# A change to a kernel

A Trainium2 kernel in raw Bass. Each change is traced through the code before it is run; then its result is given, and at the end why.

## The inputs

From the reference program:

~~~python
D_MODEL = 2048
BATCH = 1
SEQ = 512
DEPTH = 1
N_MIXERS = 4
N_SWA = (DEPTH + 3) // N_MIXERS
N_RWKV = (DEPTH + 2) // N_MIXERS
N_MLSTM = (DEPTH + 1) // N_MIXERS
N_FOX = DEPTH // N_MIXERS
SWA_HEAD_DIM = 64
SWA_HEADS = D_MODEL // SWA_HEAD_DIM
SWA_KV_HEADS = SWA_HEADS // 8
SWA_GROUP = SWA_HEADS // SWA_KV_HEADS
SWA_WIDTH = SWA_HEADS * SWA_HEAD_DIM
SWA_KV_WIDTH = SWA_KV_HEADS * SWA_HEAD_DIM
SWA_IN = 2 * SWA_WIDTH + 2 * SWA_KV_WIDTH
SWA_WINDOW = 128
SWA_BLOCK = 128
REL_BUCKETS = 32
REL_MAX_DIST = 128
RWKV_HEAD_DIM = 64
RWKV_HEADS = D_MODEL // RWKV_HEAD_DIM
RWKV_DECAY_LORA = 96
RWKV_AAA_LORA = 96
RWKV_N_MIX = 6
MLSTM_HEADS = 8
MLSTM_V_DIM = D_MODEL // MLSTM_HEADS
MLSTM_QK_DIM = MLSTM_V_DIM // 2
MLSTM_QK_WIDTH = MLSTM_HEADS * MLSTM_QK_DIM
MLSTM_V_WIDTH = MLSTM_HEADS * MLSTM_V_DIM
MLSTM_IN = 2 * MLSTM_QK_WIDTH + 3 * MLSTM_V_WIDTH + 2 * MLSTM_HEADS
MLSTM_CHUNK = 128
FOX_HEAD_DIM = 64
FOX_HEADS = D_MODEL // FOX_HEAD_DIM
FOX_BLOCK = 128
def setup_inputs(seed=0):
    out = dict(first_inputs(seed))
    for name, value in second_inputs(seed + 1).items():
        if name != "x":
            out[name + "_2"] = value
    return out
def setup_inputs(seed=0):
    import zlib
    import numpy as np
    out = dict(_drawn_inputs(seed))
    spreads = {}
    factors = {'swa_norm': 4.766,
     'swa_q_gain': 8.0,
     'swa_k_gain': 8.0,
     'swa_sinks': 8.0,
     'attn_norm_w_2': 4.489,
     'diff_subln_w_2': 7.967,
     'mla_q_norm_w_2': 8.0,
     'mla_kv_norm_w_2': 8.0,
     'final_norm_w_2': 2.865}
    for name, (base, spread) in spreads.items():
        noise = np.random.default_rng([zlib.crc32(name.encode()), seed]).standard_normal(out[name].shape)
        drawn = base * np.exp(spread * noise) if base else spread * noise
        out[name] = __import__('jax').numpy.asarray(drawn.astype(out[name].dtype))
    for name, factor in factors.items():
        out[name] = (out[name] * factor).astype(out[name].dtype)
    return out
~~~

## The kernel

This version passes the check below. Parts that the changes do not touch are left out, as marked.

~~~python
from contextlib import ExitStack
import math
import numpy as np
import concourse.bass as bass
from concourse import mybir
F32 = mybir.dt.float32
F32R = mybir.dt.float32r
ALU = mybir.AluOpType
ACT = mybir.ActivationFunctionType
AX = mybir.AxisListType
P = 128
D = 2048
S = 512
NT = S // P
KC = D // P
CW = 512
EPS = 1e-6
AHEAD = 3
WARM = 7
HD = 64
KVH = 4
GROUP = 8
SUM_QUARTERS = {4: (1, 0), 5: (1, 1), 6: (1, 2), 8: (1, 3), 12: (1, 7), 13: (1, 8), 20: (1, 11), 23: (1, 14),
                25: (2, 0), 26: (2, 1), 27: (2, 2), 28: (2, 3), 36: (2, 7), 37: (2, 8), 40: (2, 11), 43: (2, 14)}
SKEW = 32
# ... lines 26 to 33 stand in the diff
KEYS = S + META
HEADS = 8
QKD = 64
# ... lines 37 to 53 left out
NTH = {"out1": 0, "k": 1, "v": 2, "out2": 3}
# ... lines 55 to 57 left out
for slot, of in enumerate((("k", 0), ("out1", 0), ("k", 1), ("k", 2), ("out1", 1), ("out1", 2), ("out1", 3), ("k", 3),
                           *(("v", i) for i in range(4)), *(("out2", i) for i in range(4)))):
    SUM_SLOT[of] = slot
SIGNED_AT, META_UNITS = 4 * KC + 1, 104
# ... lines 62 to 68 left out
def alibi_distance():
    q = np.arange(P)[:, None]
    tiles = []
    for j in range(NT):
        rel = P * j + q - np.arange((j + 1) * P)[None, :]
# ... lines 74 to 88 left out
def t5_onehot():
# ... lines 90 to 94 left out
    marks = np.zeros((33, BIAS_W), np.float32)
    marks[bucket[inside], np.nonzero(inside)[0]] = 1.0
    marks[32, ~inside] = 1.0
    return marks
def build(nc, a, out):
    with ExitStack() as ctx:
# ... lines 101 to 111 left out
        def over(name, shape, offset, dt=F32):
            return place(name, shape, dt, offset)[0]
        def sem(name):
            return ctx.enter_context(nc.semaphore(name))
        setA_hi, SETA = place("setA_hi", [P, KC, S], F32R)
        setA_lo = sb("setA_lo", [P, KC, S], F32R)
# ... lines 118 to 123 stand in the diff
        kT_hi = over("kT_hi", [P, S], B_HI + 24576, F32R)
        k_twice = over("k_twice", [P, NT, 2, HD], B_HI + 26624)
        kT_lo = over("kT_lo", [P, S], B_HI + 26624, F32R)
        sm = over("sm", [P, 2, 2, 256], B_HI + 28672)
        w_raw = sb("w_raw", [P, 2, 4, CW])
        w_hi = sb("w_hi", [P, 4, CW], F32R)
        w_lo = sb("w_lo", [P, 4, CW], F32R)
        stage, STAGE = place("stage", [P, NT, CW])
        work, WORK = place("work", [P, NT, CW])
        x_in = over("x_in", [P, NT, CW], WORK)
        qT_b = over("qT_b", [P, GROUP // 2, S], WORK, F32R)
        ident = sb("ident", [P, P])
        gain_in = sb("gain_in", [P, KC])
        gain_qk = over("gain_qk", [P, 2, HD], B_LO + 4096)
        sinks = sb("sinks", [P, KVH * GROUP])
        sink_g = sb("sink_g", [P, GROUP])
        rel = over("rel", [33, KVH * GROUP], B_LO + 5120)
        marks = over("marks", [33, BIAS_W], B_LO)
        bias_row = over("bias_row", [KVH * GROUP, BIAS_W], B_LO + 2048)
        half = sb("half", [P, 32])
        warmed = sb("warmed", [P, 1])
        ss_x = sb("ss_x", [P, NT])
        r_x = sb("r_x", [P, NT])
        ss_q = sb("ss_q", [P, 32])
        r_q = sb("r_q", [P, 32])
# ... lines 149 to 157 left out
        gain_2 = sb("gain_2", [P, KC])
        kn, MISC = place("kn", [P, NT, KVH, HD])
        v_nat = sb("v_nat", [P, NT, KVH, HD])
        vg = sb("vg", [P, NT, HD])
        p_w, P_W = place("p_w", [P, 2, 2, 256])
        pT = sb("pT", [P, 2, 4, P])
        mask, MASK = place("mask", [P, KEYS])
        meta_nat = over("meta_nat", [2 * META, D], SETA + 24576)
        meta_sq = over("meta_sq", [2 * META, D], SETA + 57344)
        xr = over("xr", [P, 2, NT, CW], MISC)
        sm2 = over("sm2", [P, 2, KEYS], MISC)
        p2 = over("p2", [P, 2, 2, KEYS], MISC + 4224)
# ... lines 170 to 201 left out
        metaT = sb("metaT", [P, META_UNITS, META], F32R)
# ... lines 203 to 216 left out
        meta_f = over("meta_f", [P, KC, META], MISC + 16384)
# ... lines 218 to 261 left out
        acc = [ctx.enter_context(nc.psum_tensor(f"acc{t}", [P, CW], F32)) for t in range(NT)]
        sc2 = ctx.enter_context(nc.psum_tensor("sc2", [P, 2 * CW], F32))
        sc = [sc2[:, 0:CW], sc2[:, CW:2 * CW]]
        turn = [ctx.enter_context(nc.psum_tensor(f"turn{t}", [P, CW], F32)) for t in range(2)]
        o_ps = turn[1]
        turn_pair, sc_pair = [turn[0][:], turn[1][:]], sc
# ... lines 268 to 270 left out
        qa_d = nc.dram_tensor("qa_d", (S, HEADS * VD), F32).ap()
        qb_d = nc.dram_tensor("qb_d", (S, HEADS * QB), F32).ap()
        kvb_d = nc.dram_tensor("kvb_d", (KEYS, D), F32).ap()
# ... lines 274 to 286 stand in the diff
        s_bias = sem("s_bias")
        s_var, s_root = sem("s_var"), sem("s_root")
        s_qsq, s_qvar, s_qsqrt = sem("s_qsq"), sem("s_qvar"), sem("s_qsqrt")
# ... lines 290 to 294 left out
        s_tr, s_pT, s_pv, s_o = sem("s_tr"), sem("s_pT"), sem("s_pv"), sem("s_o")
        s_silu, s_og = sem("s_silu"), sem("s_og")
        s_xin, s_x1, s_x1d, s_x1back = sem("s_xin"), sem("s_x1"), sem("s_x1d"), sem("s_x1back")
# ... lines 298 to 304 stand in the diff
        s_st, s_gld, s_zero = sem("s_st"), sem("s_gld"), sem("s_zero")
        s_lam, s_alibi, s_fin_w, s_x1in, s_h2, s_fin = (sem("s_" + n) for n in ("lam", "alibi", "fin_w", "x1in", "h2", "fin"))
        s_qp_hi = sem("s_qp_hi")
# ... lines 308 to 313 left out
        s_block, s_sum2, s_sum3, s_sum4 = (sem(f"s_{n}") for n in ("block", "sum2", "sum3", "sum4"))
# ... lines 315 to 317 left out
        s_lastacc, s_p1, s_x1pair, s_comb = sem("s_lastacc"), sem("s_p1"), sem("s_x1pair"), sem("s_comb")
        class Attend:
            def __init__(self, kind):
# ... lines 321 to 324 left out
                self.ld_qk = [sem(f"s_{kind}_ld_qk{i}") for i in range(2)]
                self.ld_v = [sem(f"s_{kind}_ld_v{i}") for i in range(2)]
                self.full, self.free, self.score, self.m, self.p, self.pv, self.o, self.pT, self.pTm = (
                    sem(f"s_{kind}_{n}") for n in ("full", "free", "score", "m", "p", "pv", "o", "pT", "pTm"))
# ... lines 329 to 338 left out
        x2 = a["x"]
# ... lines 340 to 343 left out
        lows, raws, tiles = [0, 0], [0, 0], [0] * 8
        single = set()
        def load(which, n, singly=False):
# ... lines 347 to 379 left out
        F_LAST = B[35]
# ... lines 381 to 392 left out
        def wait_low(eng, f):
            if kind[f] == SPLIT:
                eng.wait_ge(s_lo, 8 + number[f] + 1)
            elif kind[f] == SUMMED:
                eng.wait_ge(s_wlo, number[f] + 1)
            else:
                eng.wait_ge(s_lastlo, number[f] + 1)
        def w_at(f):
            n = f - F_LAST
            if n < 0 or EARLY_WL <= n < EARLY_WL + 4:
                return w_hi[:, f % 4], w_lo[:, f % 4]
            if n < EARLY_WL:
                return wl_hi[:, n], wl_lo[:, n]
            return we_hi[:, n - 12], we_lo[:, n - 12]
# ... lines 407 to 431 left out
        def stage_of(m, cols=CW):
# ... lines 433 to 442 left out
        def _(sp):
            w_in = a["swa_w_in"].rearrange("(q k p) c -> p q k c", p=P, k=4)
            w_out = a["swa_w_out"].rearrange("(q k p) c -> p q k c", p=P, k=4)
            w_out2 = a["w_out"].rearrange("(q k p) c -> p q k c", p=P, k=4)
            def small(dst, src):
                sp.dma_start(dst, src).then_inc(s_small, 16)
            group = [0]
            def next_slot():
                g = group[0]
                group[0] += 1
                free_slot(sp, g)
                return loads[g][0]
            def load_chunk(w, col, quads=(0, 1, 2, 3)):
                for rows in quads:
                    slot = next_slot()
                    sp.dma_start(w_raw[:, slot], w[:, rows, :, col:col + CW]).then_inc(s_raw[slot], 16)
            def load_tile(f, src):
                slot, i, _ = raw_at[f]
                free_tile(sp, f)
                sp.dma_start(w_raw[:, slot, i], src).then_inc(s_tile[4 * slot + i], 16)
            def load_pair(c, w):
                rows, col = w.rearrange("(k p) c -> k p c", p=P), PAIR_COL[c]
                w_a, w_b = rows[:, :, col:col + CW], rows[:, :, col + CW:col + 2 * CW]
                def sums_there(m):
                    if m % 2 == 0:
                        sp.wait_ge(s_sum2, 32 * (SUM_SLOT[c, m // 2] + 1))
                        sp.wait_ge(s_sum4, 16 * (SUM_SLOT[c, m // 2] + 1))
# ... lines 470 to 488 left out
                for m in range(8):
                    load_tile(B[c] + FIRST + 3 * m, w_a[H2[c][m]])
                    load_tile(B[c] + FIRST + 3 * m + 1, sum_d[c][m, :, 3])
                    load_tile(B[c] + FIRST + 3 * m + 2, w_b[H2[c][m]])
                    if c == "out2" and m >= 4:
# ... lines 494 to 511 stand in the diff
            small(gain_qk[:, 0], a["swa_q_gain"].partition_broadcast(P))
            small(gain_qk[:, 1], a["swa_k_gain"].partition_broadcast(P))
            for i in range(4):
                load_chunk(w_in, i * CW)
            for i in range(4):
                load_chunk(w_in, i * CW + 2560)
            small(gain_2[:], a["attn_norm_w"])
            load_chunk(w_out, 0)
# ... lines 520 to 523 left out
            load_chunk(w_out, 3 * CW, quads=(1, 2, 3))
            for dst, name in ((gain_cq, "mla_q_norm_w"), (gain_ckv, "mla_kv_norm_w"), (cos, "cos"), (sin, "sin"),
                              (cos_m, "cos_m"), (sin_m, "sin_m"), (slopes, "slopes")):
                sp.dma_start(dst[:] if name not in ("cos", "sin") else dst[:].rearrange("p t d -> p (t d)"),
                             a[name]).then_inc(s_small2, 16)
            sp.dma_start(subln[:], a["diff_subln_w"].partition_broadcast(P)).then_inc(s_small2, 16)
            sp.wait_ge(s_row_d, 16)
            sp.dma_start(mask[:], a["mask"]).then_inc(s_small2, 16)
# ... lines 532 to 541 left out
            for j in range(1, 3):
                slot = next_slot()
                sp.dma_start(w_raw[:, slot], w_uq[:, :, j * CW:(j + 1) * CW]).then_inc(s_raw[slot], 16)
            for j in range(2):
                slot = next_slot()
                sp.dma_start(w_raw[:, slot, 0:2], w_ukv[:, :, 2 * j * CW:(2 * j + 1) * CW]).then_inc(s_raw[slot], 16)
                sp.dma_start(w_raw[:, slot, 2:4], w_ukv[:, :, (2 * j + 1) * CW:(2 * j + 2) * CW]).then_inc(s_raw_2nd[j], 16)
# ... lines 549 to 557 left out
            for t in range(NT):
                rows = out[t * P:(t + 1) * P, :].rearrange("p (c w) -> p c w", c=4)
                first = 0 if t < NT - 1 else 2
                sp.wait_ge(s_fin, 2 * t + 1)
                sp.dma_start(rows[:, first:3], h2[:, first:3, t]).then_inc(s_out, 16)
                sp.wait_ge(s_fin, 2 * t + 2)
                sp.dma_start(rows[:, 3], h2_last[:, t]).then_inc(s_out, 16)
            sp.wait_ge(s_out, 16 * (2 * NT + 1))
        @block.tensor
        def _(pe):
            mm = nc.tensor.matmul
            def project(c, k, t, hi, lo, cols=CW, K=KC, kc=None):
# ... lines 570 to 572 left out
                if k == 0 and c == 12:
                    if t >= 2:
                        pe.wait_ge(s_dif, t - 1)
                    else:
                        pe.wait_ge(s_comb, t + 5)
                elif k == 0 and c == 19:
                    if t < 2:
                        pe.wait_ge(s_comb, 8 * NTH["v"] + 7 + t)
                    elif t == 2:
                        pe.wait_ge(s_mevac, 4)
                elif k == 0:
                    pe.wait_ge(s_evac, 4 * E[c] + (t + 2) % 4 + 1 if c == 13 else 4 * E[c] + t + 1)
                rows = slice(t * P, (t + 1) * P)
                kc = k if kc is None else kc
                wh, wl = (w[:, 0:cols] for w in w_at(n))
# ... lines 588 to 594 left out
            def project_meta(m, k, lhs, cols=CW, K=KC, slot=None):
# ... lines 596 to 598 left out
                mm(dst, lhs, w_hi[:, slot, 0:cols], start=(k == 0), stop=False)
                last = mm(dst, lhs, w_lo[:, slot, 0:cols], start=False, stop=(k == K - 1))
                if k == K - 1:
                    last.then_inc(s_meta, 1)
            def turn4(b, bank, tiles):
                pe.wait_ge(s_turn_lo, b + 1)
                for t, tile in enumerate(tiles):
                    last = nc.tensor.transpose(turn[bank][:, t * P:(t + 1) * P], tile, ident[:])
# ... lines 607 to 612 stand in the diff
            pe.sem_inc(DIFF.pv, EARLY)
            pe.wait_ge(s_ident, 2)
# ... lines 615 to 635 stand in the diff
                for t in range(NT):
                    project(0, k, t, setA_hi, setA_lo)
            pe.wait_ge(s_rel, 1)
            pe.wait_ge(s_small, 80)
            mm(sc[0][0:32, 0:BIAS_W], rel[:], marks[:], start=True, stop=True).then_inc(s_row_ps, 1)
            for k in range(KC):
                for t in range(NT):
                    project(1, k, t, setA_hi, setA_lo)
# ... lines 644 to 653 left out
            def scores(g, u):
# ... lines 655 to 657 left out
                pe.wait_ge(s_m, g * UNITS + u + EARLY)
# ... lines 659 to 719 left out
            def product(c, p, i, hi, lo, dst, start, stop):
                wh, wl = w_at(B[c] + p)
# ... lines 722 to 728 left out
            def project_pair(c, straight):
                n, h1, h2 = NTH[c], H1[c], H2[c]
                pe.wait_ge(s_s, 2 * SUM_AT[c] + 4)
                for m in range(8):
                    for j in range(4):
                        p = 4 * m + j
                        wait_low(pe, B[c] + p)
                        for i in range(2):
# ... lines 737 to 741 left out
                            elif j == 2:
                                if m == 0:
                                    pe.wait_ge(s_evac, 4 * E[straight] + 4 + i + 1)
                                product(c, p, i, sx_hi[:, 0, m, top], sx_lo[:, 0, m, top], acc[i][:], m == 0, m == 7)
                            else:
                                if m == 0:
                                    pe.wait_ge(s_evac, 4 * E[straight] + 4 + 2 + i + 1)
                                product(c, p, i, setB_hi[:, h2[m], low], setB_lo[:, h2[m], low], acc[2 + i][:], m == 0, m == 7)
                for m in range(8):
                    for j in range(3):
                        p = FIRST + 3 * m + j
                        wait_low(pe, B[c] + p)
                        for i in range(2):
# ... lines 755 to 761 left out
                            else:
                                if m == 0:
                                    pe.wait_ge(s_w, 2 * n + i + 1)
                                product(c, p, i, sy_hi[:, 1, m, top], sy_lo[:, 1, m, top], acc[i][:], m == 0, m == 7)
            project_pair("out1", 9)
            def x1_turn(b, signal, count, src):
                if b % 4 == 0:
                    pe.wait_ge(signal, count)
                f = b % 4
                turn4(b, f % 2, [src[:, t, f * P:(f + 1) * P] for t in range(NT)])
            for k in range(KC):
                if k == 4:
                    pe.wait_ge(s_comb, 2)
                if 4 <= k < 8:
                    x1_turn(32 + k - 4, s_x1, 2, xr[:, 0])
                if 8 <= k < 12:
                    x1_turn(36 + k - 8, s_x1, 3, xr[:, 1])
                if k >= 12:
# ... lines 780 to 792 stand in the diff
                if 4 <= k < 8:
                    x1_turn(44 + k - 4, s_x1, 4, stage)
                if k == 8:
                    pe.wait_ge(s_turn_lo, 44 + EARLY)
                if k >= 12:
                    pe.wait_ge(s_turn_lo, 44 + (k - 12) + 1 + EARLY)
                kc = X1_ORDER[k]
                for t in range(NT):
                    if t == NT - 1:
                        project_meta(0, k, meta_window(4 * kc + 1), 320)
                    project(13, k, t, setA_hi, setA_lo, 320, kc=kc)
            for k in range(KC):
                for t in range(NT):
                    project(14, k, t, setA_hi, setA_lo)
# ... lines 807 to 813 left out
            def meta_product(c, p, unit, start, stop):
                wh, wl = w_at(B[c] + p)
# ... lines 816 to 819 left out
            def project_mid(c):
                n, h1, h2, (X0, X1) = NTH[c], H1[c], H2[c], banks_of[c]
                for m in range(8):
                    for j in range(3):
                        p = 3 * m + j
                        wait_low(pe, B[c] + p)
                        for i in range(2):
                            top = slice(i * P, (i + 1) * P)
                            if j == 0:
                                if m == 0 and c == "k":
                                    pe.wait_ge(s_turn_lo, 48 + EARLY)
                                elif m == 0:
                                    pe.wait_ge(s_comb, 8 * NTH["k"] + 5 + i)
                                product(c, p, i, setA_hi[:, h1[m], top], setA_lo[:, h1[m], top], X0[i], m == 0, m == 7)
                                if i == 0:
                                    if m == 0 and c == "k":
                                        pe.wait_ge(s_evac, 4 * E[14] + 4 + 3)
# ... lines 837 to 839 left out
                            elif j == 1:
                                if m == 0 and c == "k":
                                    pe.wait_ge(s_s, 2 * SUM_AT["x"] + 8)
                                    pe.wait_ge(s_evac, 4 * E[14] + 4 + i + 1)
                                elif m == 0:
                                    pe.wait_ge(s_comb, 8 * NTH["k"] + 7 + i)
# ... lines 846 to 1078 left out
            def project_last(n, t):
# ... lines 1080 to 1087 left out
                wh, wl = w_at(F_LAST + n)
# ... lines 1089 to 1100 left out
        def _(act):
            def make_hi(f):
# ... lines 1103 to 1105 left out
                else:
# ... lines 1107 to 1109 left out
                    elif i == 0:
                        act.wait_ge(s_raw[slot], target)
# ... lines 1112 to 1118 left out
                nc.scalar.activation(w_at(f)[0], raw_of(f), ACT.Copy).then_inc(done, 1)
            def split_hi(c, k):
                make_hi(B[c] + k + AHEAD)
            def evacuate(c, scale, end=None, cols=CW, dst=stage):
                end = B[c] + KC if end is None else end
                for n, t in enumerate((2, 3, 0, 1) if c == 12 else range(NT)):
# ... lines 1125 to 1128 left out
                    nc.scalar.activation(dst[:, t, 0:cols], acc[t][:, 0:cols], ACT.Copy,
                                         scale=scale[:, t:t + 1] if scale is not None else 1.0).then_inc(s_evac, 1)
            def evacuate_meta(m, cols=CW):
# ... lines 1132 to 1135 left out
                nc.scalar.activation(sum_of(m)[:, 0:cols], bank[32:32 + rows, 0:cols], ACT.Copy).then_inc(s_mtmp, 1)
# ... lines 1137 to 1144 left out
            def store(c, dst, col, m=None, src=stage, signal=s_st):
                cols = slice(col, col + CW)
                act.wait_ge(s_evac, 4 * E[c] + 8)
                act.dma_start(dst[0:S, :].rearrange("(t p) c -> p t c", p=P)[:, :, cols], src[:]).then_inc(signal, 16)
                if m is not None:
                    store_meta(m, dst, col)
            def turn_hi(b, bank, dst, gain):
                act.wait_ge(s_turned, b + 1)
                nc.scalar.activation(dst, turn[bank][:], ACT.Copy, scale=gain).then_inc(s_turn_hi, 1)
            act.dma_start(w_raw[:, 0, 0], a["swa_w_in"][0:P, 2048:2048 + CW]).then_inc(s_w0, 16)
            act.dma_start(gain_in[:], a["swa_norm"]).then_inc(s_gain_in, 16)
            act.sem_inc(s_evac, 4)
            act.sem_inc(MLA.free, 1)
            act.sem_inc(DIFF.free, 1)
            act.wait_ge(s_ident, 2)
# ... lines 1160 to 1173 stand in the diff
            act.wait_ge(s_row_ps, 1)
            nc.scalar.activation(bias_row[:], sc[0][0:32, 0:BIAS_W], ACT.Copy).then_inc(s_row, 1)
            act.wait_ge(s_row, 1)
            act.dma_start(row_d, bias_row[:].unsqueeze(1).to_broadcast([32, SKEW + 1, BIAS_W])).then_inc(s_row_d, 16)
# ... lines 1178 to 1181 left out
            def weigh(g, u):
                act.wait_ge(s_m, g * UNITS + u + 1 + EARLY)
                act.wait_ge(s_tr, g * UNITS + u + 1)
                first = P if u % NT == 0 else 0
                for h in range(2):
                    nc.scalar.activation(p_w[:, u % 2, h, first:], sm[:, u % 2, h, first:], ACT.Exp,
                                         bias=negm[:, u % 2, h:h + 1], scale=-1.0, accum_out=den[:, u % 2, h:h + 1])
                nc.scalar.activation(sink_e[:, u % 2], sink_d[:, u % 2], ACT.Exp).then_inc(s_p, 1)
            def keep_pT(g, u):
                act.wait_ge(s_tr, g * UNITS + u + 1 + EARLY)
                act.wait_ge(s_pv, g * UNITS + u + 1)
                nc.scalar.activation(pT[:, u % 2].rearrange("p a q -> p (a q)"), turn[0][:], ACT.Copy).then_inc(s_pT, 1)
            def keep_qT(g, b):
                act.wait_ge(s_qturn, g * 5 + b + 1)
                if b == 0:
                    nc.scalar.activation(kT_hi[:], turn[1][:], ACT.Copy).then_inc(s_qhi, 1)
# ... lines 1198 to 1202 left out
            for g in range(4):
                for H in range(32):
# ... lines 1205 to 1219 left out
                    if H == 0:
                        act.wait_ge(s_evac, 4 * E[g + 1] + 8)
# ... lines 1222 to 1229 left out
            def gate_sigmoid(g):
                act.wait_ge(s_evac, 4 * E[g + 5] + 8)
# ... lines 1232 to 1243 left out
            def load_xr(j, t):
                cols, tiles = slice((j + 1) * CW, (j + 2) * CW), slice(t, t + 1)
# ... lines 1246 to 1254 left out
            def split_s(c, b):
# ... lines 1256 to 1258 left out
                nc.scalar.activation(x_hi[:, :, pairs], sf[:, 0:2], ACT.Copy).then_inc(s_shi, 1)
                nc.scalar.activation(y_hi[:, :, pairs], sf[:, 2:4], ACT.Copy).then_inc(s_shi, 1)
            def begin_pair(c, straight, scale=None):
                for t in range(NT):
# ... lines 1263 to 1267 left out
                    nc.scalar.activation(stage[:, t], acc[t][:], ACT.Copy,
                                         scale=scale[:, t:t + 1] if scale is not None else 1.0).then_inc(s_evac, 1)
            def keep_p1(c):
                bank, last = (banks_of[c][0], 21) if c in banks_of else (turn_pair, FIRST - 4)
                for i in range(2):
# ... lines 1273 to 1276 left out
                    nc.scalar.activation(parts_of[c][0][:, i], bank[i], ACT.Copy).then_inc(s_p1, 1)
            def scale_part(c, part, i):
                signal, n = ((s_comb, 8 * NTH[c] + 1 + i), (s_dif, 2 * NTH[c] + 1 + i),
                             (s_comb, 8 * NTH[c] + 7 + i), (s_comb, 8 * NTH[c] + 3 + i))[part]
                t, rows = i + (2 if part in (1, 3) else 0), parts_of[c][part][:, i]
                act.wait_ge(signal, n)
                nc.scalar.activation(rows, rows, ACT.Copy, scale=r_2[:, t:t + 1]).then_inc(s_scaled, 1)
            def store_half(n, src, col, signal):
                act.wait_ge(s_scaled, n)
                act.dma_start(kv_d[0:S, :].rearrange("(t p) c -> p t c", p=P)[:, :, col:col + CW], src[:]).then_inc(signal, 16)
# ... lines 1287 to 1300 left out
            for p in range(AHEAD + 1, PAIR + AHEAD):
                make_hi(B["out1"] + p)
                if p in (18, 20, 22, 24):
                    t = (p - 18) // 2
                    store_x1(0, 1, stage[:], slice(t, t + 1))
# ... lines 1306 to 1309 left out
                    act.wait_ge(s_x1d, 64)
                    act.wait_ge(s_x1sq, 4)
                    keep_p1("out1")
# ... lines 1313 to 1318 stand in the diff
                    store_x1(1, 2, xr[:, 0])
                    for t in range(NT):
# ... lines 1321 to 1337 left out
                if k == 12:
                    act.wait_ge(s_metaF, 1)
                    for n, sign in enumerate((1.0, -1.0)):
                        nc.scalar.activation(metaT[:, SIGNED_AT + n:SIGNED_AT + 32:4], meta_f[:, 0:8], ACT.Copy, scale=sign)
                    nc.scalar.activation(metaT[:, 1:4 * KC:4], meta_f[:], ACT.Copy).then_inc(s_metaH, 1)
# ... lines 1343 to 1360 left out
            for k in range(KC):
# ... lines 1362 to 1367 left out
                if k == 7:
                    act.wait_ge(s_kpe_ps, 1)
                    for f in range(2):
                        last = nc.scalar.activation(ckvmT[:, f, 0:META], sc[0][:, (f + 1) * META:(f + 2) * META], ACT.Copy,
                                                    scale=gain_ckv[:, f:f + 1])
# ... lines 1373 to 1573 left out
            def load_x1_tile(c, t):
                cols, tiles = slice(c * CW, (c + 1) * CW), slice(t, t + 1)
# ... lines 1576 to 1802 left out
        def _(dve):
            V = nc.vector
            def turn_lo(b, bank, dst, hi, gain):
                dve.wait_ge(s_turn_hi, b + 1)
                V.scalar_tensor_tensor(dst, turn[bank][:], gain, hi.bitcast(F32), ALU.mult, ALU.subtract).then_inc(s_turn_lo, 1)
            dve.sem_inc(s_turn_lo, EARLY)
            dve.sem_inc(s_m, EARLY)
            dve.sem_inc(s_qT, EARLY)
            dve.sem_inc(s_o, 1)
            dve.sem_inc(s_mevac, 1)
            for A in (MLA, DIFF):
                dve.sem_inc(A.m, 1)
                dve.sem_inc(A.o, 1)
            V.memset(metaT[:].bitcast(F32), 0.0)
# ... lines 1817 to 1828 stand in the diff
            dve.wait_ge(s_small, 80)
            after(dve, V.tensor_tensor(gain_qk[:, 0], gain_qk[:, 0], gain_qk[:, 1], ALU.mult))
            after(dve, V.tensor_scalar(gain_qk[:, 0], gain_qk[:, 0], HD ** -0.5, None, ALU.mult))
            dve.wait_ge(s_evac, 8)
            k_st = stage[:, :, 0:256]
            after(dve, V.tensor_tensor(work[:, :, 0:256], k_st, k_st, ALU.mult))
            after(dve, V.tensor_reduce(ss_q[:, 0:16].rearrange("p (t h) -> p t h", t=NT),
                                       work[:, :, 0:256].rearrange("p t (h d) -> p t h d", d=HD), AX.X, ALU.add))
            V.tensor_scalar(ss_q[:, 0:16], ss_q[:, 0:16], 1.0 / HD, EPS, ALU.mult, ALU.add).then_inc(s_var, 1)
            V.tensor_copy(v_nat[:], stage[:, :, 256:512].rearrange("p t (h d) -> p t h d", d=HD)).then_inc(s_kn, 1)
            dve.wait_ge(s_root, ROOT_K)
            for t in range(NT):
                last = V.tensor_tensor(kn[:, t], stage[:, t, 0:256].rearrange("p (h d) -> p h d", d=HD),
                                       r_q[:, 4 * t:4 * t + 4].unsqueeze(2).to_broadcast([P, KVH, HD]), ALU.mult)
# ... lines 1843 to 1847 left out
            def low_qT(g, b):
                dve.wait_ge(s_qhi, g * 5 + b + 1)
                if b == 0:
                    V.tensor_tensor(kT_lo[:], turn[1][:], kT_hi[:].bitcast(F32), ALU.subtract).then_inc(s_qT, 1)
# ... lines 1852 to 1856 left out
            def soften(g, u):
# ... lines 1858 to 1868 left out
                V.tensor_tensor(sink_d[:, u % 2], negm[:, u % 2], sink_p[:, u % 2], ALU.subtract).then_inc(s_m, 1)
# ... lines 1870 to 1873 left out
            def keep_o(g, u):
                dve.wait_ge(s_pv, g * UNITS + u + 1 + EARLY)
                hp, j = u // NT, u % NT
                dst = o_nat[:, bass.ds(g, 1), j, hp * P:(hp + 1) * P].rearrange("p o (h d) -> p (o h) d", h=2)
                V.tensor_tensor(dst, o_ps[:, 0:P].rearrange("p (h d) -> p h d", h=2),
                                rden[:, u % 2].unsqueeze(2).to_broadcast([P, 2, HD]), ALU.mult).then_inc(s_o, 1)
# ... lines 1880 to 1941 left out
            def split_s_lo(c, b):
                n, size, sf = 2 * (SUM_AT[c] + b), 2 if c == "x" else 4, sums_of[c]
                pairs = slice(size * b, size * (b + 1))
                x_hi, x_lo, y_hi, y_lo = (mx_hi, mx_lo, my_hi, my_lo) if c == "x" else (sx_hi, sx_lo, sy_hi, sy_lo)
# ... lines 1946 to 2011 left out
            def begin_mid(c):
# ... lines 2013 to 2015 left out
                for i in range(2):
                    product_done(c, 3, i, 23)
                    dve.wait_ge(s_p1, n + i + 1)
                    V.tensor_tensor(c_d[:, i], X1[i], c_p[:, i], ALU.subtract).then_inc(s_v, 1)
                group_lo(c, 26)
                for i in range(2):
                    dve.wait_ge(s_v, n + i + 1)
                    product_done(c, 2, i, 22)
                    V.tensor_tensor(c_w[:, i], acc[i][:], c_d[:, i], ALU.add).then_inc(s_w, 1)
            def end_mid(c, turn=None):
                n, (c_p, c_d, c_w, c_22), (X0, X1) = 8 * NTH[c], parts_of[c], banks_of[c]
                dve.wait_ge(s_w, 2 * NTH[c] + 2)
                for i in range(2):
                    product_done(c, 4, i, 45)
                    V.tensor_tensor(c_p[:, i], X0[i], c_p[:, i], ALU.add).then_inc(s_comb, 1)
                group_lo(c, 48)
                group_lo(c, 49)
                for i in range(2):
                    product_done(c, 5, i, 46)
                    V.tensor_tensor(c_22[:, i], X1[i], c_w[:, i], ALU.add).then_inc(s_comb, 1)
                group_lo(c, 50)
                for i in range(2):
                    V.tensor_tensor(c_d[:, i], X1[i], c_d[:, i], ALU.add).then_inc(s_comb, 1)
                    group_lo(c, 51 + i)
                for i in range(2):
                    dve.wait_ge(s_comb, n + 3 + i)
                    product_done(c, 6, i, 47)
                    V.tensor_tensor(c_w[:, i], acc[i][:], c_w[:, i], ALU.add).then_inc(s_comb, 1)
# ... lines 2044 to 2046 left out
            def last_mid(c):
                c_d, X0 = parts_of[c][1], banks_of[c][0]
                dve.wait_ge(s_comb, 8 * NTH[c] + 8)
                for i in range(2):
                    product_done(c, 7, i, 55)
                    V.tensor_tensor(c_d[:, i], X0[i], c_d[:, i], ALU.subtract).then_inc(s_dif, 1)
# ... lines 2053 to 2062 left out
            for m in range(8):
                for j in range(4):
                    group_lo("out1", 4 * m + j)
                if m == 3:
                    dve.wait_ge(s_evac, 4 * E[9] + 8)
# ... lines 2068 to 2071 left out
            for p in range(FIRST + 4, PAIR):
                group_lo("out1", p)
            end_second("out1")
# ... lines 2075 to 2081 stand in the diff
                turn_lo(b, b % 2, setA_lo[:, kc], setA_hi[:, kc], gain_2[:, kc:kc + 1])
# ... lines 2083 to 2090 stand in the diff
            x1_wholes(0)
            x1_differences(0, 0)
            dve.wait_ge(s_metaH, 1)
            top_hi = metaT[:, 1:4 * 8:4].bitcast(F32)
            V.tensor_tensor(metaT[:, SIGNED_AT + 2:SIGNED_AT + 32:4], meta_f[:, 0:8], top_hi, ALU.subtract)
            V.tensor_tensor(metaT[:, SIGNED_AT + 3:SIGNED_AT + 32:4], top_hi, meta_f[:, 0:8], ALU.subtract)
            V.tensor_tensor(metaT[:, 3:4 * KC:4], meta_f[:], metaT[:, 1:4 * KC:4].bitcast(F32), ALU.subtract).then_inc(s_metaT, 1)
# ... lines 2098 to 2101 left out
            dve.wait_ge(s_evac, 4 * E[12] + 8)
# ... lines 2103 to 2106 left out
            dve.wait_ge(s_metaT, 1)
# ... lines 2108 to 2114 left out
            dve.wait_ge(s_turn_lo, 48 + EARLY)
# ... lines 2116 to 2141 left out
            dve.wait_ge(s_evac, 4 * E[13] + 8)
# ... lines 2143 to 2361 left out
            for m in range(8):
                for j in range(4):
                    group_lo("out2", 4 * m + j)
                if m == 3:
                    dve.wait_ge(s_evac, 4 * E[32] + 8)
# ... lines 2367 to 2403 left out
_INS = ["x", "rel_bias", "swa_norm", "swa_w_in", "swa_q_gain", "swa_k_gain", "swa_sinks", "swa_w_out", "meta_tokens_2",
        "attn_norm_w_2", "w_in_2", "diff_lambda_2", "diff_subln_w_2", "mla_q_norm_w_2", "w_uq_2", "mla_kv_norm_w_2",
        "w_ukv_2", "w_out_2", "final_norm_w_2"]
def kernel(**inputs):
    import numpy as _np
# ... lines 2409 to 2413 left out
    def give(name, v):
        arrays[f"in_{name}"] = v
        args[name] = nc.dram_tensor(f"in_{name}", v.shape, _mybir.dt.float32, kind="ExternalInput").ap()
    for name in _INS:
        v = _np.ascontiguousarray(inputs[name])
# ... lines 2419 to 2424 stand in the diff
    give("mask", causal_mask())
    give("alibi", alibi_distance())
    give("slopes", _np.tile(_np.exp2(-8.0 * _np.arange(1, HEADS + 1) / HEADS).astype(_np.float32), (P, 1)))
# ... lines 2428 to 2430 left out
    return r.results[0]["out0"].reshape(1, S, D)
~~~

## The check

Each version is built for the chip and then run in the instruction-level simulator with its race detector on. The run must end, and the outputs must be finite and agree with the reference within bounds. A version can fail by a data race, a semaphore race, a deadlock, NaN or inf, wrong values, a read of memory that it has not written, or a refusal by the build. The simulator fills memory that was never written with NaN and refuses most reads of bytes that still belong to an earlier tile.

## Change 1, to the kernel above

~~~diff
--- before.py
+++ after.py
@@ -26,8 +26,9 @@
 BIAS_W = 384
 BANNED = -1e30
 UNITS = (GROUP // 2) * NT
-X_AT = [0, 128, 256, 512, 1024, 1536, 2048]
-X_SUMS = [7, 9, 11, 13]
+X_AT = [0, 1, 2, 4, 8, 16]
+X_SUMS = [8, 10, 12, 14]
+HI_FIRST = 3
 EARLY = 2
 BANK_CUT = 272
 META = 16
@@ -118,6 +119,7 @@
         setB_hi, B_HI = place("setB_hi", [P, KC, S], F32R)
         setB_lo, B_LO = place("setB_lo", [P, KC, S], F32R)
         x_nat = over("x_nat", [P, NT, D], B_HI)
+        x_t = over("x_t", [P, KC, S], B_LO)
         o_nat = over("o_nat", [P, 4, NT, CW], B_LO)
         bias = over("bias", [P, GROUP, 256], B_HI)
         qT_a = over("qT_a", [P, GROUP // 2, S], B_HI + 16384, F32R)
@@ -274,13 +276,14 @@
         gate_d = nc.dram_tensor("gate_d", (S, CW), F32).ap()
         sum_d = {c: nc.dram_tensor(f"sum_{c}", (8, P, 4, CW), F32).ap() for c in NTH}
         row_d = nc.dram_tensor("row_d", (KVH * GROUP, SKEW + 1, BIAS_W), F32).ap()
-        s_w0, s_gain_in = sem("s_w0"), sem("s_gain_in")
+        s_w0, s_w1, s_gain_in = sem("s_w0"), sem("s_w1"), sem("s_gain_in")
         s_raw = [sem(f"s_raw{i}") for i in range(2)]
         s_raw_2nd = [sem(f"s_raw_2nd{i}") for i in range(2)]
         s_hi, s_lo, s_used = sem("s_hi"), sem("s_lo"), sem("s_used")
         s_acc, s_evac = sem("s_acc"), sem("s_evac")
         s_turned, s_turn_hi, s_turn_lo = sem("s_turned"), sem("s_turn_hi"), sem("s_turn_lo")
-        s_x = [sem(f"s_x_in{j}") for j in range(len(X_AT) - 1)]
+        s_x = sem("s_x_in")
+        s_xt = [sem(f"s_xt_in{j}") for j in range(len(X_AT) - 1)]
         s_small, s_ident = sem("s_small"), sem("s_ident")
         s_half, s_rel = sem("s_half"), sem("s_rel")
         s_row_ps, s_row, s_row_d = sem("s_row_ps"), sem("s_row"), sem("s_row_d")
@@ -298,7 +301,7 @@
         s_xr = [sem(f"s_xr{j}") for j in range(2)]
         s_x1sq = sem("s_x1sq")
         s_small2, s_out = sem("s_small2"), sem("s_out")
-        s_meta_in, s_mturn, s_metaF, s_metaH, s_metaT = (sem("s_" + n) for n in ("meta_in", "mturn", "metaF", "metaH", "metaT"))
+        s_meta_in, s_metaF, s_metaH, s_metaT = (sem("s_" + n) for n in ("meta_in", "metaF", "metaH", "metaT"))
         s_meta, s_mtmp, s_mevac, s_mstage, s_mst = (sem("s_" + n) for n in ("meta", "mtmp", "mevac", "mstage", "mst"))
         s_kpe, s_kpe_ps, s_kpeT, s_ckvm = sem("s_kpe"), sem("s_kpe_ps"), sem("s_kpeT"), sem("s_ckvm")
         s_short = [sem(f"s_short{i}") for i in range(2)]
@@ -494,18 +497,26 @@
                         q = 2 * (m - 4)
                         sp.wait_ge(s_used, B[c] + FIRST + 4)
                         sp.dma_start(wl_raw[:, q:q + 2], w_out2[:, ORDER[q] // 4, q % 4:q % 4 + 2, 3 * CW:D]).then_inc(s_wl[m - 4], 16)
-            def load_x(j):
-                cols = slice(X_AT[j], X_AT[j + 1])
-                sp.dma_start(x_nat[:, :, cols], x2.rearrange("(t p) c -> p t c", p=P)[:, :, cols]).then_inc(s_x[j], 16)
+            def load_xt(j):
+                tiles = slice(X_AT[j], X_AT[j + 1])
+                sp.dma_start(x_t[:, tiles], a["x_t"].rearrange("(k p) s -> p k s", p=P)[:, tiles]).then_inc(s_xt[j], 16)
+            def load_x(t):
+                sp.dma_start(x_nat[:, t], x2[t * P:(t + 1) * P]).then_inc(s_x, 16)
+            load_xt(0)
+            next_slot()
+            sp.dma_start(w_raw[:, 0, 1], w_in[:, 0, 1, 2048:2048 + CW]).then_inc(s_w1, 16)
+            load_xt(1)
+            sp.dma_start(w_raw[:, 0, 2:4], w_in[:, 0, 2:4, 2048:2048 + CW]).then_inc(s_raw[0], 16)
+            load_xt(2)
+            load_xt(3)
+            load_chunk(w_in, 2048, quads=(1,))
+            load_xt(4)
+            load_chunk(w_in, 2048, quads=(2,))
             load_x(0)
             load_x(1)
-            sp.dma_start(w_raw[:, next_slot(), 1:4], w_in[:, 0, 1:4, 2048:2048 + CW]).then_inc(s_raw[0], 16)
+            load_chunk(w_in, 2048, quads=(3,))
             load_x(2)
             load_x(3)
-            load_chunk(w_in, 2048, quads=(1,))
-            load_x(4)
-            load_x(5)
-            load_chunk(w_in, 2048, quads=(2, 3))
             small(rel[0:32, :], a["rel_bias"])
             small(marks[:], a["t5_marks"])
             small(sinks[:], a["swa_sinks"].partition_broadcast(P))
@@ -607,6 +618,7 @@
                 last.then_inc(s_turned, 1)
                 return last
             pe.sem_inc(s_used, 4)
+            pe.sem_inc(s_turned, KC)
             pe.sem_inc(s_tr, EARLY)
             pe.sem_inc(s_pv, EARLY)
             pe.sem_inc(MLA.pv, EARLY)
@@ -615,21 +627,20 @@
             for n in range(WARM):
                 mm(sc[1][:, 0:P], ident[:], ident[:], start=True, stop=True)
             for k in range(KC):
-                for b in ([0, 1] if k == 0 else [k + 1] if k + 1 < KC else []):
-                    if b * P in X_AT:
-                        pe.wait_ge(s_x[X_AT.index(b * P)], 16)
-                    turn4(b, b % 2, [x_nat[:, t, b * P:(b + 1) * P] for t in range(NT)])
-                if k == 0:
-                    pe.wait_ge(s_turn_hi, 1)
-                    wait_low(pe, 0)
-                    wh, wl = w_at(0)
+                if k < HI_FIRST:
+                    wh, wl = w_at(k)
+                    pe.wait_ge(s_hi, k + 1)
+                    pe.wait_ge(s_turn_hi, k + 1)
                     for t in range(NT):
-                        pe.wait_ge(s_evac, t + 1)
-                        mm(acc[t][:], setA_hi[:, 0, t * P:(t + 1) * P], wh, start=True, stop=False)
-                        mm(acc[t][:], setA_hi[:, 0, t * P:(t + 1) * P], wl, start=False, stop=False)
-                    pe.wait_ge(s_turn_lo, 1 + EARLY)
+                        if k == 0:
+                            pe.wait_ge(s_evac, t + 1)
+                        mm(acc[t][:], setA_hi[:, k, t * P:(t + 1) * P], wh, start=(k == 0), stop=False)
+                    pe.wait_ge(s_turn_lo, k + 1 + EARLY)
                     for t in range(NT):
-                        last = mm(acc[t][:], setA_lo[:, 0, t * P:(t + 1) * P], wh, start=False, stop=False)
+                        mm(acc[t][:], setA_lo[:, k, t * P:(t + 1) * P], wh, start=False, stop=False)
+                    wait_low(pe, k)
+                    for t in range(NT):
+                        last = mm(acc[t][:], setA_hi[:, k, t * P:(t + 1) * P], wl, start=False, stop=False)
                     last.then_inc(s_used, 1)
                     continue
                 pe.wait_ge(s_turn_lo, k + 1 + EARLY)
@@ -780,13 +791,6 @@
                     x1_turn(40 + k - 12, s_x1back, 16, stage)
                 for t in (2, 3, 0, 1):
                     project(12, k, t, setB_hi, setB_lo)
-                if k == 9:
-                    pe.wait_ge(s_meta_in, 32)
-                    pe.wait_ge(s_comb, 8)
-                    for f in range(KC):
-                        last = nc.tensor.transpose(sc[1][:, f * META:(f + 1) * META], meta_nat[0:META, f * P:(f + 1) * P],
-                                                   ident[0:META, 0:META])
-                    last.then_inc(s_mturn, 1)
             pe.wait_ge(s_turn_lo, 40 + EARLY)
             pe.wait_ge(s_metaT, 1)
             for k in range(KC):
@@ -1160,14 +1164,21 @@
             nc.scalar.activation(warmed[:], ident[:, 0:1], ACT.Copy)
             act.wait_ge(s_w0, 16)
             nc.scalar.activation(w_hi[:, 0], w_raw[:, 0, 0], ACT.Copy).then_inc(s_hi, 1)
+            def x_hi(k):
+                if k in X_AT:
+                    act.wait_ge(s_xt[X_AT.index(k)], 16)
+                nc.scalar.activation(setA_hi[:, k], x_t[:, k], ACT.Copy, scale=gain_in[:, k:k + 1]).then_inc(s_turn_hi, 1)
             act.wait_ge(s_gain_in, 16)
-            turn_hi(0, 0, setA_hi[:, 0], gain_in[:, 0:1])
+            x_hi(0)
+            act.wait_ge(s_w1, 16)
+            nc.scalar.activation(w_hi[:, 1], w_raw[:, 0, 1], ACT.Copy).then_inc(s_hi, 1)
+            x_hi(1)
             act.wait_ge(s_raw[0], 16)
-            for f in range(1, AHEAD):
-                nc.scalar.activation(w_hi[:, f], w_raw[:, 0, f], ACT.Copy).then_inc(s_hi, 1)
+            nc.scalar.activation(w_hi[:, 2], w_raw[:, 0, 2], ACT.Copy).then_inc(s_hi, 1)
+            x_hi(2)
             for k in range(KC):
-                if k + 1 < KC:
-                    turn_hi(k + 1, (k + 1) % 2, setA_hi[:, k + 1], gain_in[:, k + 1:k + 2])
+                if k + AHEAD < KC:
+                    x_hi(k + AHEAD)
                 split_hi(0, k)
             act.wait_ge(s_root, ROOT_X)
             evacuate(0, r_x)
@@ -1313,6 +1324,7 @@
                 if p == FIRST + 20:
                     for n in range(2):
                         act.dma_start(meta_nat[n * META:(n + 1) * META], a["meta_tokens"]).then_inc(s_meta_in, 16)
+                    act.dma_start(meta_f[:].rearrange("p k m -> p (k m)"), a["meta_t"]).then_inc(s_meta_in, 16)
             for k in range(KC):
                 split_hi(12, k)
                 if k == 2:
@@ -1817,12 +1829,13 @@
             V.memset(ss_kv[:], 1.0)
             V.memset(rel[32:33, :], BANNED).then_inc(s_rel, 1)
             for b in range(KC):
-                turn_lo(b, b % 2, setA_lo[:, b], setA_hi[:, b], gain_in[:, b:b + 1])
+                dve.wait_ge(s_turn_hi, b + 1)
+                V.scalar_tensor_tensor(setA_lo[:, b], x_t[:, b], gain_in[:, b:b + 1], setA_hi[:, b].bitcast(F32),
+                                       ALU.mult, ALU.subtract).then_inc(s_turn_lo, 1)
                 if b in X_SUMS:
-                    if b == X_SUMS[0]:
-                        for signal in s_x:
-                            dve.wait_ge(signal, 16)
                     t = X_SUMS.index(b)
+                    if t == 0:
+                        dve.wait_ge(s_x, 64)
                     after(dve, V.tensor_tensor_reduce(work[:].rearrange("p t c -> p (t c)"), x_nat[:, t], x_nat[:, t], 1.0, 0.0,
                                                       ALU.mult, ALU.add, ss_x[:, t:t + 1]))
             V.tensor_scalar(ss_x[:], ss_x[:], 1.0 / D, EPS, ALU.mult, ALU.add).then_inc(s_var, 1)
@@ -2075,7 +2088,7 @@
             for j in range(2):
                 dve.wait_ge(s_xr[j], 64)
                 V.tensor_tensor(xr[:, j], xr[:, j], (stage, work)[j][:], ALU.add).then_inc(s_x1, 1)
-            dve.wait_ge(s_meta_in, 32)
+            dve.wait_ge(s_meta_in, 48)
             after(dve, V.tensor_tensor_reduce(meta_sq[:], meta_nat[:], meta_nat[:], 1.0, 0.0, ALU.mult, ALU.add, ss_m[:]))
             V.tensor_scalar(ss_m[:], ss_m[:], 1.0 / D, EPS, ALU.mult, ALU.add).then_inc(s_var, 1)
             def x1_lo(b, kc):
@@ -2083,8 +2096,7 @@
             dve.wait_ge(s_small, 96)
             for f in range(8):
                 x1_lo(32 + f, 4 + f)
-            dve.wait_ge(s_mturn, 1)
-            V.tensor_tensor(meta_f[:], sc[1][:, 0:KC * META].rearrange("p (k m) -> p k m", k=KC),
+            V.tensor_tensor(meta_f[:], meta_f[:],
                             gain_2[:].unsqueeze(2).to_broadcast([P, KC, META]), ALU.mult).then_inc(s_metaF, 1)
             dve.wait_ge(s_turn_lo, 40 + EARLY)
             dve.wait_ge(s_x1d, 96)
@@ -2419,6 +2431,8 @@
         name = name.removesuffix("_2")
         v = v[0] if v.shape[0] == 1 else v
         give(name, _np.ascontiguousarray(v.reshape(-1, P).T) if name in _BY_PARTITION else v)
+    give("x_t", _np.ascontiguousarray(_np.asarray(inputs["x"])[0].T))
+    give("meta_t", _np.ascontiguousarray(_np.asarray(inputs["meta_tokens_2"]).reshape(META, KC, P).transpose(2, 1, 0).reshape(P, -1)))
     give("t5_marks", t5_onehot())
     for name, v in zip(("cos", "cos_m", "sin", "sin_m"), rotations()):
         give(name, v)
~~~

### Trace

1. The diff in order.
- Constants: `X_AT` becomes k-tile indices [0,1,2,4,8,16], `X_SUMS` becomes [8,10,12,14], and `HI_FIRST` is new.
- Buffer: `x_t` [P, KC, S] F32 is placed over `B_LO`.
- Semaphores: `s_w1` and the list `s_xt` are added, `s_x` becomes one semaphore, `s_mturn` goes.
- SP: new `load_xt`, row-wise `load_x`, and quad loads of `w_in` interleaved with them.
- PE: `s_turned` is credited by KC, the x transposes go, k = 0..2 get a new matmul order, and the meta transposes go.
- ACT: `x_hi` replaces `turn_hi` for x, and `meta_f` gets a DMA.
- DVE: the low part comes from `x_t`, the sums wait for `s_x` at 64, the meta wait becomes 48, and `meta_f` is scaled in place.
- Host: `x_t` and `meta_t` are given.

2. Host layouts. `x_t` is x[0].T, [2048, 512], and `rearrange("(k p) s -> p k s")` gives tile k, partition p = feature k*128+p. The old transposes put the same value in `setA_hi[:, k]`. `meta_t` reshapes (META, KC, P), transposes to (P, KC, META) and flattens to [128, 256], which matches `meta_f` [P, KC, META]. Both shapes agree.

3. x load counts. `X_AT` has 6 entries, so there are 5 `s_xt` semaphores, j = 0..4, tiles 0, 1, 2-3, 4-7, 8-15. `x_hi(k)` waits when k is in `X_AT`, thus at 0, 1, 2, 4, 8. Tile 3 follows tile 2 on ACT, and tile 15 follows tile 8. All x tiles are covered, each semaphore having one DMA. `s_x` takes four DMAs, 4*16 = 64, and DVE waits for the whole 64, so a partial mix cannot satisfy it.

4. Turn counters. ACT increments `s_turn_hi` once for each of k = 0,1,2, then for k+3 up to 15: 16 in all, as before. DVE gives 16 to `s_turn_lo`. PE formerly incremented `s_turned` 16 times; `pe.sem_inc(s_turned, KC)` restores that base for the later `turn4(b)` with b from 16 or 32. DVE at b reads `setA_hi[:, b]` after `s_turn_hi` ≥ b+1, which ACT meets in order. The count closes.

5. First weights. ACT makes `w_hi[0]` from `s_w0`, `w_hi[1]` from `s_w1` and `w_hi[2]` from `s_raw[0]` ≥ 16, whose DMA brings rows 2:4. `split_hi(0, 0)` then makes tile 3 from the same DMA. The low part of tile 1, made on DVE or elsewhere by left-out lines, needs `w_raw[:, 0, 1]`; if its reader first waits for `s_hi` ≥ 2, then `s_w1` is covered. Those lines are not shown. PE at k = 1 waits for `s_hi` ≥ 2, `s_turn_hi` ≥ 2, `s_turn_lo` and `wait_low(pe, 1)` before the reads each guards. Start is only at k = 0, high product, one per bank, so accumulation is unchanged in value.

6. Where do the bytes of `x_t` lie, and who else uses them early? 16 tiles of 512*4 = 2048 bytes are 32768 bytes from `B_LO`, exactly `setB_lo`. The printed placements inside are:
- `marks` at B_LO, 384*4 = 1536 bytes, in tile 0;
- `bias_row` at B_LO+2048, 1536 bytes, in tile 1;
- `gain_qk` at B_LO+4096, 512 bytes, in tile 2;
- `rel` at B_LO+5120, 32*4 = 128 bytes on partitions 0..32, in tile 2, columns 256..287.

Before the change x was only in `x_nat` over `B_HI`, so these were free during the x phase.

7. The SP writers of those constants, `small(rel[0:32, :], ...)`, `small(marks[:], ...)` and the two `small(...)` calls into `gain_qk`, follow `load_chunk(w_in, 2048, quads=(3,))`. That is group 3, slot 1, which must wait until group 1 (tiles 4-7) leaves the raw slot. Splitting tile 7 needs `w_hi[3]` free, hence PE finished with k = 3, which in turn needed `s_turn_lo` for tiles 0..3, the last reads of `x_t` tiles 0..3. Given that reading of `free_slot`, whose lines are left out, these DMAs are ordered after the readers of tiles 0..2. `bias_row` is written after `s_row_ps`, later still.

8. The remaining writer of `rel` is on DVE: `V.memset(rel[32:33, :], BANNED).then_inc(s_rel, 1)`, printed just above the loop over b. It writes partition 32, bytes B_LO+5120 to +5247. `load_xt(2)` on SP has `X_AT[2]:X_AT[3]` = 2:4 and writes partition 32, bytes B_LO+4096 to +8191. The memset bytes are inside.
   Is there an order? SP before `load_xt(2)` issues `load_xt(0)`, `next_slot()` (group 0), the `s_w1` load, `load_xt(1)` and the `s_raw[0]` load. None of the printed lines waits for DVE or for `s_rel`; the first slot needs nobody's release. DVE before the memset runs `sem_inc`s and memsets, and waits for no `s_xt`. The only printed reader of `s_rel` is PE, `pe.wait_ge(s_rel, 1)`, after the first projection. So two writes to the same bytes from DMA and VectorE are unordered.

9. The consequence in each order. If the DMA lands last, row 32 of `rel` holds 32 values of x instead of -1e30 when PE multiplies `rel` by `marks`, so out-of-window keys are not banned. If the memset lands last, `x_t[32, 2, 256:288]` is -1e30 and goes through `x_hi(2)` into the projection. A good result exists in neither order, but the conflict itself arises first, within the first microseconds.

10. The meta part. `meta_f` lies at MISC+16384 and `xr` takes 2*4*512*4 = 16384 bytes from MISC, so the two only touch. The DMA on ACT is issued at p == FIRST + 20; earlier users of the bytes (`p_w`, `pT` or others in that region) ended with attention. The wait of 48 covers three DMAs of 16. The in-place multiply has equal input and output patterns. `s_mturn` had its only increment and only wait removed together. No fault is found here from the printed lines.

11. Weighing. Layouts, counters and weight order hold. The certain fault is the unordered pair from step 8: the DVE memset of `rel[32:33]` against the DMA of `load_xt(2)` into `x_t` tile 2. The race detector should report the overlap first. The forecast is a data race.

Verdict before the run: it fails with a data race (chance of passing: 4 in 100).

### Result

The version failed with a data race.

~~~text
RaceCondition: Single-core race (core 0)
WRITE(x_t_54) without proper synchronization with prior op WRITE(rel_74) which is DVE instruction #3, but this WRITE is only synchronized with DVE instructions through #0. The current op is SDMA packets on HWDGE queue of SP (qSPDynamicHW) engines 0,1,2,3,4,5,6,7,8,9,10,11,12,13,14,15 (#4 on engine 0).
Prior Instruction I-14933 : DVE Memset out=[dt.float32@rel_74_set+1024:[[32, 1], [1, 32]]] mode=Const constant=4048155338  update:S[s_rel]++1
Current Instruction I-205 :  SP DMACopy out=[dt.float32@x_t_54_set+1024:[[8192, 128], [512, 2], [1, 512]]] in=[dt.float32@in_x_t_set+131072:[[512, 128], [65536, 2], [1, 512]]] queue=qSPDynamicHW mode=Copy oob_is_err=True cce_op=AluOpType.bypass single_packet=False ant_dge_precooked=True  update:S[s_xt_in2]+=16
~~~

## Trying a fix

Step 8 found this: DVE #3 (`rel_74`, +1024, partition 32) is the `s_rel` memset; SP I-205 is `load_xt(2)` into `x_t`. The sentinel must follow the last readers of tile 2, so the memset moves behind the DVE loop; an SP wait alone would let the load overwrite it.

~~~diff
--- before.py
+++ after.py
@@ -1828,5 +1828,4 @@
             V.memset(metaT[:].bitcast(F32), 0.0)
             V.memset(ss_kv[:], 1.0)
-            V.memset(rel[32:33, :], BANNED).then_inc(s_rel, 1)
             for b in range(KC):
                 dve.wait_ge(s_turn_hi, b + 1)
@@ -1840,4 +1839,5 @@
                                                       ALU.mult, ALU.add, ss_x[:, t:t + 1]))
             V.tensor_scalar(ss_x[:], ss_x[:], 1.0 / D, EPS, ALU.mult, ALU.add).then_inc(s_var, 1)
+            V.memset(rel[32:33, :], BANNED).then_inc(s_rel, 1)
             dve.wait_ge(s_small, 80)
             after(dve, V.tensor_tensor(gain_qk[:, 0], gain_qk[:, 0], gain_qk[:, 1], ALU.mult))
~~~

At the new place DVE has passed `s_turn_hi` at 16, so tile 2 has landed and ACT has read it; DVE's own read of it comes before the `after` waits of the loop. `s_rel` still rises once, and PE waits for it only after projection 0, which the DVE loop does not await, so no cycle appears. The DMA into `rel[0:32]` misses partition 32. Left-out early writers over `B_LO` or `pT`'s end under `meta_f` remain the main risk. Chance of passing: 77 in 100.

The patched version passed the check.

The run confirms the move for the checker; the patched version was not run on a chip. It cures the fault, since the sentinel is now written after tile 2 has been read. It gives up only the early memset: PE reaches `s_rel` after `k = 15`, whose `s_turn_lo` wait already needs the whole DVE loop. The end of pass `b == 2` would serve only with a wait or an explicit drain for DVE's own read of tile 2, since `s_turn_hi` at 3 means only that ACT has read it; that place was not run. The forecast's left-out early writers were a guess. Its words that the DVE loop does not await projection 0 hold only for the end of that projection. The loop waits for ACT, whose `split_hi` calls stand between the `x_hi` calls and, if step 7 reads the left-out lines rightly, await early passes of PE. The last `x_hi` comes before `split_hi(0, 12)`, so on that reading there is no cycle, and the run met none.

## Why change 1 failed

Two writes of the same bytes need an order, and the message itself asks for it; the order must also keep the sentinel behind the last reader of tile 2. Before the change the opening loads of x went to `x_nat` over `B_HI`, so none of them touched the bytes of the early memset.

A chip would be harmed by the code itself: unordered, either write can destroy the other's data. The outputs of neither order were seen.

The trace in hindsight. The forecast was right, and step 8 decided it; the byte ranges of steps 6 and 8 recount correctly. Step 6's list of printed placements is not complete: the diff also prints `o_nat` over `B_LO`, which plays no part in this race. Step 7 rested on the left-out `free_slot`, step 5 on the left-out low splits. Step 8's "the first slot needs nobody's release" also leaned on `free_slot`; the message confirms that no DVE order past #0 arises there. Step 9 sends -1e30 through `x_hi(2)`, which holds only if ACT reads after the memset; DVE's low part, formed later in its queue, takes it either way. Step 5's "unchanged in value" is too strong: for k = 0 the same products are added in another order, so the fp32 sums may round differently, and the check compares within bounds. Step 10's "earlier users of the bytes" was a guess, and by the printed shapes, if the left-out allocator packs them in order, `p_w` ends before `meta_f` and only the end of `pT` lies under it. The patched version keeps the code of steps 5, 7 and 10, so its pass settles those doubts, for the checker only.

To carry over. When a change lays a new buffer over an old region, list every tensor placed in those bytes with its writers and readers, small memsets of one row included. Then look for the order, by a wait or an explicit drain, that puts each tensor's use, from its first write to its last read, wholly before the new DMA or wholly after the last reader of the bytes it shares with the buffer.
